# A change to a kernel

A Trainium2 kernel in raw Bass. Each change is traced through the code before it is run; then its result is given, and at the end why.

## The inputs

From the reference program:

~~~python
D_MODEL = 1024
BATCH = 1
SEQ = 1024
DEPTH = 1
D_MIX = D_MODEL
ROPE_THETA = 500000.0
Q_BLOCK = 128
NSA_HEADS = 8
NSA_KV_GROUPS = 2
NSA_HPG = NSA_HEADS // NSA_KV_GROUPS
NSA_HEAD_DIM = 64
NSA_ROPE_DIM = NSA_HEAD_DIM // 4
CMP_BLOCK = 32
CMP_STRIDE = 16
CMP_HIDDEN = 4 * NSA_HEAD_DIM
SLC_BLOCK = 64
SLC_TOPK = 16
WINDOW = 512
FORCE_SCORE = 1e9
MLA_HEADS = 8
MLA_NOPE_DIM = 64
MLA_ROPE_DIM = 32
MLA_V_DIM = 64
MLA_Q_RANK = 384
MLA_KV_RANK = 256
D_FF = 2816
ALPHA = (2.0 * DEPTH) ** 0.25
BETA = (8.0 * DEPTH) ** -0.25
N_MOD = 9
EPS = 1e-5
NSA_Q = NSA_HEADS * NSA_HEAD_DIM
NSA_KV = NSA_KV_GROUPS * NSA_HEAD_DIM
NSA_GATE = 3 * NSA_HEADS
IN_SIZES = [NSA_Q] + [NSA_KV] * 6 + [NSA_GATE, MLA_Q_RANK, MLA_KV_RANK, MLA_ROPE_DIM]
D_IN = sum(IN_SIZES)
kernel_name = "hymba_nsa_mla_macaron_deepnorm_adaln"
_drawn_inputs = setup_inputs
def setup_inputs(seed: int = 0) -> dict:
    key = jax.random.key(seed)
    ks = jax.random.split(key, 24)
    n = lambda k, shape, s: jax.random.normal(k, shape, jnp.float32) * s
    L = DEPTH
    return {
        "x": n(ks[0], (BATCH, SEQ, D_MODEL), 1.0),
        "c": n(ks[1], (BATCH, D_MODEL), 1.0),
        "w_ada": n(ks[2], (L, D_MODEL, N_MOD * D_MODEL), 0.25 * D_MODEL ** -0.5),
        "b_ada": n(ks[3], (L, N_MOD * D_MODEL), 0.01),
        "ln_g": 1.0 + n(ks[4], (L, 3, D_MODEL), 0.02),
        "ln_b": n(ks[5], (L, 3, D_MODEL), 0.02),
        "ffn1_wg": n(ks[6], (L, D_MODEL, D_FF), D_MODEL ** -0.5),
        "ffn1_wu": n(ks[7], (L, D_MODEL, D_FF), D_MODEL ** -0.5),
        "ffn1_wd": n(ks[8], (L, D_FF, D_MODEL), BETA * D_FF ** -0.5),
        "w_in": n(ks[9], (L, D_MODEL, D_IN), D_MODEL ** -0.5),
        "cmp_k_pos": n(ks[10], (L, CMP_BLOCK, NSA_HEAD_DIM), 0.02),
        "cmp_k_w1": n(ks[11], (L, CMP_BLOCK * NSA_HEAD_DIM, CMP_HIDDEN), (CMP_BLOCK * NSA_HEAD_DIM) ** -0.5),
        "cmp_k_w2": n(ks[12], (L, CMP_HIDDEN, NSA_HEAD_DIM), CMP_HIDDEN ** -0.5),
        "cmp_v_pos": n(ks[13], (L, CMP_BLOCK, NSA_HEAD_DIM), 0.02),
        "cmp_v_w1": n(ks[14], (L, CMP_BLOCK * NSA_HEAD_DIM, CMP_HIDDEN), (CMP_BLOCK * NSA_HEAD_DIM) ** -0.5),
        "cmp_v_w2": n(ks[15], (L, CMP_HIDDEN, NSA_HEAD_DIM), CMP_HIDDEN ** -0.5),
        "mla_q_norm": 1.0 + n(ks[16], (L, MLA_Q_RANK), 0.02),
        "mla_kv_norm": 1.0 + n(ks[17], (L, MLA_KV_RANK), 0.02),
        "mla_w_uq": n(ks[18], (L, MLA_Q_RANK, MLA_HEADS * (MLA_NOPE_DIM + MLA_ROPE_DIM)), MLA_Q_RANK ** -0.5),
        "mla_w_ukv": n(ks[19], (L, MLA_KV_RANK, MLA_HEADS * (MLA_NOPE_DIM + MLA_V_DIM)), MLA_KV_RANK ** -0.5),
        "w_out": n(ks[20], (L, D_MIX, D_MODEL), BETA * D_MIX ** -0.5),
        "ffn2_wg": n(ks[21], (L, D_MODEL, D_FF), D_MODEL ** -0.5),
        "ffn2_wu": n(ks[22], (L, D_MODEL, D_FF), D_MODEL ** -0.5),
        "ffn2_wd": n(ks[23], (L, D_FF, D_MODEL), BETA * D_FF ** -0.5),
    }
def setup_inputs(seed=0):
    import zlib
    import numpy as np
    out = dict(_drawn_inputs(seed))
    spreads = {}
    factors = {'b_ada': 7.767,
     'cmp_k_pos': 50.813,
     'cmp_k_w1': 3.713,
     'cmp_k_w2': 3.694,
     'cmp_v_pos': 64.0,
     'mla_q_norm': 8.0,
     'mla_kv_norm': 8.0}
    for name, (base, spread) in spreads.items():
        noise = np.random.default_rng([zlib.crc32(name.encode()), seed]).standard_normal(out[name].shape)
        drawn = base * np.exp(spread * noise) if base else spread * noise
        out[name] = __import__('jax').numpy.asarray(drawn.astype(out[name].dtype))
    for name, factor in factors.items():
        out[name] = (out[name] * factor).astype(out[name].dtype)
    return out
~~~

## The kernel

This version passes the check below. Parts that the changes do not touch are left out, as marked.

~~~python
from contextlib import ExitStack
import concourse.bass as bass
from concourse import mybir
F32 = mybir.dt.float32
F32R = mybir.dt.float32r
ALU = mybir.AluOpType
ACT = mybir.ActivationFunctionType
AX = mybir.AxisListType.X
P = 128
HALF = 512
T = 1024
D = 1024
TT = T // P
DC = D // P
# ... lines 15 to 18 left out
LATE = N_MOD - EARLY
ALPHA = 2.0 ** 0.25
EPS = 1e-5
HD = 64
HEADS = 8
GROUPS = 2
HPG = HEADS // GROUPS
# ... lines 26 to 28 left out
N_GATE = 3 * HEADS
# ... lines 30 to 33 left out
COL_KR = COL_CKV + KV_RANK
ROPE_N = 16
ROPE_M = 32
D_IN = COL_KR + ROPE_M
LATENTS = ((COL_CQ, Q_RANK), (COL_CKV, KV_RANK))
MD = HD + ROPE_M
# ... lines 40 to 45 left out
CMP_PAD = 64
CMP_STRIDE = 16
CMP_BLOCK = 32
CMP_PAIRS = CMP_BLOCK // 2
CMP_HIDDEN = 4 * HD
WINDOW_BLOCKS = 4
MASKED = -1e30
NO_KEY = -1e20
class Scope:
    finished = []
    def __init__(self, nc, stage, side="left"):
        self.nc, self.stage, self.side, self.stack, self.sems = nc, stage, side, ExitStack(), []
# ... lines 58 to 63 left out
    def sb(self, name, shape, dt=F32):
        return self.stack.enter_context(self.nc.sbuf_tensor(f"{self.stage}_{name}", shape, dt, side=self.side))
    def ps(self, name, shape):
        return self.stack.enter_context(self.nc.psum_tensor(f"{self.stage}_{name}", shape, F32))
    def sem(self, name):
        self.sems.append(self.nc.alloc_semaphore(f"{self.stage}_{name}"))
        return self.sems[-1]
    def block(self):
        return self.stack.enter_context(self.nc.Block())
def column_sums(pe, ones, part, vectors, cols, done):
    for at, n in enumerate(vectors):
# ... lines 75 to 91 stand in the diff
        plain = units[0][3] is None
        self.by_act = [plain or m % 4 == 0 for m in range(len(units))]
        self.made = [self.by_act[:m + 1].count(self.by_act[m]) for m in range(len(units))]
        self.bank_read = self.lo_done if plain else self.placed
    def bank(self, m):
        return self.tp[:, m % self.banks, :]
    def pe(self, pe, m):
        if m >= self.banks:
            pe.wait_ge(self.bank_read, m - self.banks + 1)
        for i, tile in enumerate(self.units[m][0]):
            t = pe.transpose(self.bank(m)[:, i * P:(i + 1) * P], tile, self.ident[:, :])
        t.then_inc(self.turned, 1)
    def act(self, act, m):
        tiles, hi, lo, scale, shift = self.units[m]
        u = self.u[:, m % self.SLOTS, :]
        act.wait_ge(self.turned, m + 1)
        if scale is None:
            act.activation(hi, self.bank(m), ACT.Copy).then_inc(self.hi_act, 1)
            return
        if m >= self.SLOTS:
            act.wait_ge(self.lo_done, m - self.SLOTS + 1)
        if shift is None:
            act.activation(u, self.bank(m), ACT.Copy, scale=scale).then_inc(self.placed, 1)
        else:
            act.activation(u, self.bank(m), ACT.Identity, scale=scale, bias=shift).then_inc(self.placed, 1)
# ... lines 117 to 119 left out
    def dve(self, dve, m):
        tiles, hi, lo, scale, shift = self.units[m]
# ... lines 122 to 129 left out
def row_units(x, scale, shift, u_hi, u_lo):
    units = []
# ... lines 132 to 137 left out
class Residual:
    def __init__(self, s, norm_rows):
        self.norm_rows = norm_rows
        self.ticks = s.sem("ticks")
        if norm_rows is not None:
            self.gain, self.offset = s.sb("gain", [P, D]), s.sb("offset", [P, D])
            self.rows_in = s.sem("rows_in")
    def load(self, sp):
        if self.norm_rows is not None:
            for place, rows in zip((self.gain, self.offset), self.norm_rows):
                sp.dma_start(place[:, :], rows.to_broadcast([P, D])).then_inc(self.rows_in, 16)
    def grow(self, dve, x_sb, i):
# ... lines 150 to 158 left out
    def ends(self, i):
        return i + 1 if self.norm_rows is None else 2 * i + 2
class Normalise:
    def __init__(self, s, x_sb, name=""):
        self.x_sb = x_sb
# ... lines 164 to 204 left out
        act.activation(x, x, ACT.Identity, scale=self.rstd[:, i:i + 1], bias=self.minus_mean[:, i:i + 1]).then_inc(self.normed, 1)
KC = DC // 2
BLEND = ("a11", "s2", "s3", "s1", "a12", "a22", "s4")
WEIGHTS = ("b11", "t2", "t3", "t1", "b21", "t4", "b22")
PRODUCTS = tuple(zip(BLEND, WEIGHTS, (0, 1, 2, 3, 0, 2, 3), (False,) * 4 + (True,) * 3))
PAIRS = FC // 2
# ... lines 211 to 218 left out
AT = {step: n for n, step in enumerate(STEP)}
STEPS = len(STEP)
RING, SLOTS, LANES = 5, 7, 4
# ... lines 222 to 236 left out
    return sum(32 if step_of(at)[0] in (P1, P4, P2) else 16 for at in range(q % SLOTS, q + 1, SLOTS))
# ... lines 238 to 254 left out
    opening = plain_list("0g00 0u00 1g00 1u00 0g01 0u01 1g01 0g10 0u10 1g10 1u10 1u01 0g11 0u11 1g11 1u11")
    quarters = (0, 1, 2, 3)
    slots = ("t1", "b11", "b21", "t4", "t2", "t3", "b22")
# ... lines 258 to 270 left out
    opening = plain_list("0g00 0u00 0g10 0u10 1g10 1u10 1g00 1u00 0g01 0u01 1g01 1u01 0g11 0u11 1g11 1u11")
    quarters = (0, 2, 1, 3)
    slots = WEIGHTS
# ... lines 274 to 294 left out
        self.nc, self.h_dram, self.ident, self.plan = nc, h_dram, ident, plan
        self.src = {"g": wg[0].rearrange("(c p) n -> p c n", p=P), "u": wu[0].rearrange("(c p) n -> p c n", p=P)}
        self.src_d = wd[0].rearrange("(f p) n -> f p n", p=P)
        self.banks = s.ps("banks", [P, 8, HALF])
        self.raw = {k: s.sb(f"raw_{k}", [P, DC, P]) for k in "gu"}
# ... lines 300 to 334 left out
        self.placed, self.turned = s.sem("placed"), s.sem("turned")
# ... lines 336 to 339 left out
        self.rounded, self.split = s.sem("rounded"), s.sem("split")
        self.made, self.copied, self.mixed = s.sem("made"), s.sem("copied"), s.sem("mixed")
        self.silu_done, self.h_made, self.h_out = s.sem("silu_done"), s.sem("h_made"), s.sem("h_out")
        self.gate_in = s.sem("gate_in")
# ... lines 344 to 348 left out
        self.taken, self.gated, self.drained = s.sem("taken"), s.sem("gated"), s.sem("drained")
# ... lines 350 to 359 left out
        last = 0
        for (g, w), at in SLOT.items():
# ... lines 362 to 367 left out
        if weight in half:
# ... lines 369 to 371 left out
    def load(self, sp, f):
        for k in "gu":
            sp.dma_start(self.raw[k][:, :, :], self.src[k][:, :, f * P:(f + 1) * P]).then_inc(self.raw_in[k], 16)
# ... lines 375 to 386 left out
        for half, place in places if f > 1 else places[::-1]:
# ... lines 388 to 420 left out
        at, k = divmod(m, KC)
# ... lines 422 to 428 left out
    def place(self, act, uf, m, scale, shift):
        at, k = divmod(m, KC)
        blk = self.plan.quarters[at]
        c = blk % 2 * KC + k
        act.wait_ge(self.turned, m + 1)
        act.activation(uf[:, blk, k, :], self.banks[:, self.plan.bank(m), :], ACT.Identity, scale=scale[:, c:c + 1],
                       bias=shift[:, c:c + 1]).then_inc(self.placed, 1)
# ... lines 436 to 479 left out
        a, _, bank, joins = next(p for p in PRODUCTS if p[1] == w)
# ... lines 481 to 570 left out
        out, gate = ((self.c12[:, :], self.silu_1[:, :]), (self.u3[:, f, :], self.c21[:, :]))[t]
# ... lines 572 to 610 left out
        h, w, done = self.slot(n)[:, 0:HALF], self.slot(n)[:, HALF:D], self.slot_sem(n)
# ... lines 612 to 624 left out
        done = self.pair_in[j % LANES]
# ... lines 626 to 634 left out
        done = self.sum_in[k % LANES]
# ... lines 636 to 694 left out
        for part in parts_of(n):
# ... lines 696 to 698 left out
        for at, part in enumerate(parts):
# ... lines 700 to 716 left out
        hi, lo = self.d_hi[n % RING], self.d_lo[n % RING]
        rows = slice(i * P, (i + 1) * P)
        for at, (h, w) in enumerate(((hi, hi), (hi, lo), (lo, hi))):
# ... lines 720 to 747 left out
        for at, p in COPIES:
# ... lines 749 to 778 left out
        cols = slice(e * HALF, (e + 1) * HALF)
# ... lines 780 to 813 left out
        norm_rows, c_col = begin.sb("norm_rows", [8 * DC, P]), begin.sb("c_col", [P, DC])
# ... lines 815 to 817 left out
    ffn.x_sb, ffn.gate, ffn.h_raw, ffn.gate_count, ffn.grown_by = x_sb, gate, h_raw, 1, TT
    ffn.slots = [ffn.raw[k][:, :, :].rearrange("p c n -> p (c n)") for k in "gu"] + [h_raw[:, :, :].rearrange("p a n -> p (a n)")]
    ffn.slots += [ffn.spare[:, :], ffn.gain_rows[:, :], ffn.offset_rows[:, :], part_late[:, 0, :]]
    b_cols = cols[:, 6 * DC:8 * DC]
    ps = ffn.banks[:, 0, :]
# ... lines 823 to 825 left out
    filled, silu_ready, rows_turned, cols_out = s.sem("filled"), s.sem("silu_ready"), s.sem("rows_turned"), s.sem("cols_out")
# ... lines 827 to 832 left out
    cols_summed, columns_out = s.sem("cols_summed"), s.sem("columns_out")
# ... lines 834 to 837 left out
    block = s.block()
# ... lines 839 to 841 left out
        for at, rows in ((0, ln_g[0].rearrange("n (c p) -> (n c) p", p=P)), (3 * DC, ln_b[0].rearrange("n (c p) -> (n c) p", p=P)),
                         (6 * DC, b_ada[:, 0:EARLY * D].rearrange("l (n p) -> (l n) p", p=P))):
# ... lines 844 to 1153 left out
def feed_forward_last(nc, weights, h_dram, x_rows, gate_dram, norm_rows, ident, x_early, x_sb, uf, gate, h_raw, rest, n, norm_cols, shift,
# ... lines 1155 to 1157 left out
    gain, offset = s.sb("gain", [P, DC]), s.sb("offset", [P, DC])
# ... lines 1159 to 1161 left out
    ffn.x_sb, ffn.gate, ffn.h_raw, ffn.gate_count, ffn.grown_by = x_sb, gate, h_raw, 16, 0
    ffn.slots = [ffn.raw[k][:, :, :].rearrange("p c n -> p (c n)") for k in "gu"] + [h_raw[:, :, :].rearrange("p a n -> p (a n)")]
    ffn.slots += [ffn.spare[:, :]] + [rest[:, m * D:(m + 1) * D] for m in range(3)]
    folded, offset_scaled, x_kept = s.sem("folded"), s.sem("offset_scaled"), s.sem("x_kept")
    g_row, b_row = out_rows[0]
    out_in, scaled, stored = s.sem("out_in"), s.sem("scaled"), s.sem("stored")
# ... lines 1168 to 1172 left out
    block = s.block()
# ... lines 1174 to 1348 left out
    def _(dve):
# ... lines 1350 to 1448 left out
        for i in range(TT // 2, TT):
# ... lines 1450 to 1465 left out
            for half in ([slice(0, D)] if i < TT - 1 else [slice(0, HALF), slice(HALF, D)]):
                dve.scalar_tensor_tensor(out=x[:, half], in0=x[:, half], scalar=final.rstd[:, i:i + 1], in1=b_row[:, half],
                                         op0=ALU.mult, op1=ALU.add).then_inc(finished, 1)
    @block.tensor
    def _(pe):
# ... lines 1471 to 1478 left out
        pe.wait_ge(mix.taken, 2 * TT)
# ... lines 1480 to 1482 left out
            ffn.turn(pe, x_early, uf, m)
        ffn.open_products(pe, 5, 6)
        for m in range(3 * KC, 4 * KC):
            ffn.turn(pe, x_early, uf, m)
        ffn.open_products(pe, 6, len(ffn.plan.opening))
        for f in range(2, FC):
            for w in WEIGHTS:
                ffn.product(pe, f, w)
# ... lines 1491 to 1544 stand in the diff
        self.width, self.gate_dram, self.begun, self.places = width, gate_dram, begun, places
        self.raw = places[0] if places else s.sb("w_raw", [P, self.SLOTS, width])
        self.landed = [s.sem(f"w_landed{k}") for k in range(self.SLOTS)]
        self.src = w_dram.rearrange("(c p) n -> p c n", p=P)
        if gate_dram is not None:
            self.gate = places[1] if places else s.sb("gate", [P, w_dram.shape[1]])
            self.gate_in = s.sem("gate_in")
        if begun:
            self.home(s)
    def home(self, s):
        if self.places:
            self.hi, self.lo = self.places[2:]
        else:
# ... lines 1558 to 1569 stand in the diff
    def ahead(self, sp):
        if self.gate_dram is not None:
# ... lines 1572 to 1594 stand in the diff
            elif c == slots - 1:
# ... lines 1596 to 1724 stand in the diff
        self.u_raw, self.u_hi, self.u_lo, self.out, self.reload = u_raw, u_hi, u_lo, out, reload
        with Scope(nc, stage) as s:
            self.acc = s.ps("acc", [P, TT, HALF])
            self.gated, self.hi_ready, self.split = s.sem("gated"), s.sem("hi_ready"), s.sem("split")
            self.used, self.row_done, self.taken = s.sem("used"), s.sem("row_done"), s.sem("taken")
            self.u_hi_done, self.u_split, self.x_back = s.sem("u_hi_done"), s.sem("u_split"), s.sem("x_back")
    def place(self, which, q):
        if DC <= q < DC + Chunks.SLOTS:
            return (self.hi_late, self.lo_late)[which][:, q - DC, :]
        return self.chunks.places[2 + which][:, q % Chunks.SLOTS, :]
    def landed(self, eng, q):
        eng.wait_ge(self.chunks.landed[q % Chunks.SLOTS], (q // Chunks.SLOTS + 1) * 16)
    def sp(self, sp):
        for q in range(Chunks.SLOTS, 2 * DC):
            sp.wait_ge(self.split, q - Chunks.SLOTS + 1)
            self.chunks.load(sp, q // DC, q % DC)
            if q == DC - 1:
                for i in range(TT):
                    sp.dma_start(self.out[:, i, :], self.reload[i * P:(i + 1) * P, :]).then_inc(self.x_back, 16)
    def act(self, act):
        slots = Chunks.SLOTS
        for q in range(2 * DC):
            if q < DC:
                act.activation(self.u_hi[:, :, q, :].rearrange("p a (i n) -> p a i n", n=P),
                               self.u_raw[q].rearrange("p (a i) n -> p a i n", a=2), ACT.Copy).then_inc(self.u_hi_done, 1)
# ... lines 1750 to 1757 left out
    def low(self, dve, q):
        raw = self.chunks.raw[:, q % Chunks.SLOTS, :]
        cols = slice(q // DC * HALF, (q // DC + 1) * HALF)
# ... lines 1761 to 1770 left out
    def take(self, dve, n, i):
        dve.wait_ge(self.row_done, n * TT + i + 1)
        at = self.out[:, i, n * HALF:(n + 1) * HALF]
        dve.tensor_tensor(at, at, self.acc[:, i, :], ALU.add).then_inc(self.taken, 1)
# ... lines 1775 to 1801 left out
        for first in (0, TT // 2):
# ... lines 1803 to 1808 left out
    sem, n = ticks
# ... lines 1810 to 1823 left out
    def __init__(self, s):
        self.tmp = s.sb("rope_tmp", [P, 4, (HEADS + GROUPS) * ROPE_N // 2])
        self.ticks = (s.sem("roped"), 0)
# ... lines 1827 to 1833 left out
    def __init__(self, s, name, heads, col, width):
        self.heads, self.col, self.width = heads, col, width
        self.tmp = s.sb(name + "_tmp", [P, 4, heads * ROPE_M // 2])
        self.ticks = (s.sem(name), 0)
# ... lines 1838 to 1840 left out
        at = h[:, i, self.col:self.col + self.heads * self.width].rearrange("p (h d) -> p h d", d=self.width)
        at = at[:, :, self.width - ROPE_M:self.width]
        self.ticks = rope_rows(eng, at, self.heads, half, cos, sin, self.tmp, self.ticks)
# ... lines 1844 to 1846 left out
        blocks = s.sb("blocks", [P, 2, CMP_PAIRS, GROUPS, CMP_PAD])
# ... lines 1848 to 1860 left out
        turned, moved_act, moved_dve = s.sem("turned"), s.sem("moved_act"), s.sem("moved_dve")
        hi_done, v_hi_done = s.sem("hi_done"), s.sem("v_hi_done")
        w2_in, pos_in, padded = s.sem("w2_in"), s.sem("pos_in"), s.sem("padded")
        placed, hid_done, gelu_done, out_done = s.sem("placed"), s.sem("hid_done"), s.sem("gelu_done"), s.sem("out_done")
        c_hi_done, gate_exped = s.sem("c_hi_done"), s.sem("gate_exped")
        eps_set, squared, rooted = s.sem("eps_set"), s.sem("squared"), s.sem("rooted")
        rope = RopeLatent(s, "rope_k", 1, COL_KR, ROPE_M)
        block = s.block()
# ... lines 1869 to 1925 left out
        def _(pool):
            pool.memset(blocks[:, :, :, :, N_CMP:CMP_PAD], 0.0).then_inc(padded, 1)
            for i in range(TT):
                rope.tile(pool, h, table, i)
# ... lines 1930 to 2003 left out
    def __init__(self, s, ident, ident_r, causal, window, compressed):
        self.ident, self.ident_r, self.causal, self.window, self.compressed = ident, ident_r, causal, window, compressed
        self.width = 2 * P + TT * CMP_PAD
        self.m = s.sb("m", [P, self.width])
        self.zeroed, self.cut = s.sem("zeroed"), s.sem("cut")
# ... lines 2009 to 2016 left out
        last = m[:, 2 * P:self.width].rearrange("p (i n) -> p i n", n=CMP_PAD)
        pool.affine_select(out=last, in_=last, compare_op=ALU.is_ge, fill=MASKED, base=1 - CMP_BLOCK,
                           pattern=[[P, TT], [-CMP_STRIDE, CMP_PAD]], channel_multiplier=1).then_inc(self.cut, 1)
    def dve(self, dve):
        m = self.m
        dve.tensor_copy(self.ident_r[:, :], self.ident[:, :])
        dve.wait_ge(self.cut, 3)
        dve.tensor_copy(self.causal[:, :], m[:, 0:P])
        dve.tensor_copy(self.window[:, :], m[:, P:2 * P])
        dve.tensor_copy(self.compressed[:, :, :], m[:, 2 * P:self.width].rearrange("p (i n) -> p i n", n=CMP_PAD))
class LatentWeights:
    def __init__(self, nc, s, w_uq, w_ukv, q_norm, kv_norm):
        self.nc = nc
        self.w_uq, self.w_ukv, self.q_norm, self.kv_norm = w_uq, w_ukv, q_norm, kv_norm
        self.uq = s.sb("uq", [P, Q_RANK // P, HEADS * MD])
        self.ukv = s.sb("ukv", [P, KV_RANK // P, HEADS * P])
        self.gain = s.sb("gain", [P, (Q_RANK + KV_RANK) // P])
        self.uq_in, self.ukv_in, self.gain_in = s.sem("uq_in"), s.sem("ukv_in"), s.sem("gain_in")
# ... lines 2035 to 2038 left out
        with self.nc.allow_non_contiguous_dma(reason="two norms' gains, one column each chunk"):
# ... lines 2040 to 2043 left out
        self.h, self.table, self.weights = h, table, weights
# ... lines 2045 to 2062 left out
            self.hi_ready, self.split = s.sem("hi_ready"), s.sem("split")
            self.v_done, self.v_hi_done, self.v_lo_done, self.q_done, self.q_taken = (
                s.sem(x) for x in ("v_done", "v_hi_done", "v_lo_done", "q_done", "q_taken"))
        self.chunks = [(weights.ukv, ukv_hi, ukv_lo, c, weights.ukv_in) for c in range(self.kv_chunks)]
# ... lines 2067 to 2078 left out
    def pool(self, pool):
        for n, (raw, hi, lo, c, landed) in enumerate(self.chunks):
            pool.wait_ge(self.hi_ready, n + 1)
            pool.tensor_tensor(lo[:, c, :], raw[:, c, :], hi[:, c, :].bitcast(F32), ALU.subtract).then_inc(self.split, 1)
# ... lines 2083 to 2515 left out
            def pe(self, pe, t, side):
                g, i = divmod(t, TT)
                for pair in range(2):
                    col = COL_Q + (g * HPG + 2 * pair) * HD
                    last = pe.transpose(side[:, pair * P:(pair + 1) * P], h[:, i, col:col + P], ident[:, :])
                return last
            def act(self, act, t, side):
                for rows, hi, lo in self.places(t, side):
                    last = act.activation(hi, rows, ACT.Copy, scale=NSA_SCALE)
                return last
            def dve(self, dve, t, side):
                for rows, hi, lo in self.places(t, side):
                    last = dve.scalar_tensor_tensor(out=lo, in0=rows, scalar=NSA_SCALE, in1=hi.bitcast(F32),
                                                    op0=ALU.mult, op1=ALU.subtract)
                return last
# ... lines 2531 to 2563 left out
            def act(self, act, group, out_ps, other):
                for own, here, there in self.halves(group, out_ps):
                    last = act.activation(other[own, 0:2 * P].rearrange("p (c q) -> p c q", c=2), there, ACT.Copy)
                return last
            def dve(self, dve, group, out_ps, other):
                g, i = group // TT, tiles[group % TT]
                for own, here, there in self.halves(group, out_ps):
                    at = h[own, i, COL_Q + g * HPG * HD:COL_Q + (g + 1) * HPG * HD].rearrange("p (c q) -> p c q", c=2)
                    last = dve.tensor_tensor(at, here, other[own, 0:2 * P].rearrange("p (c q) -> p c q", c=2), ALU.add)
                return last
# ... lines 2574 to 2620 left out
            def act(self, act, what, side):
                for rows, hi, lo in self.places(what, side):
                    last = act.activation(hi, rows, ACT.Copy)
                return last
            def dve(self, dve, what, side):
                for rows, hi, lo in self.places(what, side):
                    last = dve.tensor_tensor(lo, rows, hi.bitcast(F32), ALU.subtract)
                return last
# ... lines 2629 to 2643 left out
            def act(self, act, group, out_ps, other):
                head = group // 2
                own, far = slice(head % 2 * HD, (head % 2 + 1) * HD), slice((1 - head % 2) * HD, (2 - head % 2) * HD)
                return act.activation(other[own, :], out_ps[far, :], ACT.Copy)
            def dve(self, dve, group, out_ps, other):
                head, half = divmod(group, 2)
                own, col = slice(head % 2 * HD, (head % 2 + 1) * HD), LATENT_OUT[head // 2]
                at = h[own, 4 * half:4 * half + 4, col:col + P]
                return dve.tensor_tensor(at, out_ps[own, :].rearrange("p (r q) -> p r q", q=P),
                                         other[own, :].rearrange("p (r q) -> p r q", q=P), ALU.add)
# ... lines 2654 to 2657 left out
def together(nc, stage, parts):
    with Scope(nc, stage) as s:
        block = s.block()
        @block.sync
        def _(sp):
            for part in parts:
                part.sp(sp)
        @block.tensor
        def _(pe):
            for part in parts:
                part.pe(pe)
        @block.scalar
        def _(act):
            for part in parts:
                part.act(act)
        @block.vector
        def _(dve):
            for part in parts:
                part.dve(dve)
        @block.gpsimd
        def _(pool):
            for part in parts:
                part.pool(pool)
# ... lines 2681 to 2684 left out
def layer(nc, x, c, w_ada, b_ada, ln_g, ln_b, ffn1_wg, ffn1_wu, ffn1_wd, w_in, cmp_k_pos, cmp_k_w1, cmp_k_w2,
# ... lines 2686 to 2688 left out
    gate_dram = nc.dram_tensor("gate_rows", [2, D], F32, kind="Internal").ap()
    x_dram = nc.dram_tensor("x_rows", [T, D], F32, kind="Internal").ap()
    norm_rows = lambda n: (ln_g[0, n:n + 1, :], ln_b[0, n:n + 1, :])
    h_dram = [nc.dram_tensor(f"hidden{n}", [FC, P, T], F32, kind="Internal").ap() for n in range(2)]
    x_rows = nc.dram_tensor("x_normed", [T, D], F32, kind="Internal").ap()
    with Scope(nc, "all") as a, Scope(nc, "far", side="right") as far:
        a.sb("base", [P, 32])
        ident = a.sb("ident", [P, P])
        ones = a.sb("ones", [P, P])
        table = far.sb("table", [P, TT, ROPE_N + ROPE_M])
        shift = far.sb("shift", [P, 3, DC])
        scale = far.sb("scale", [P, 3, DC])
        silu_c = far.sb("silu_c", [P, DC])
        cols = far.sb("cols", [P, 8 * DC])
        norm_cols = cols[:, 0:6 * DC].rearrange("p (a n c) -> p a n c", a=2, n=3)
        x_out = a.sem("x_out")
        with ExitStack() as h_alive:
            with Scope(nc, "cmp_w", side="right") as early:
                cmp_w1 = early.sb("w1", [P, 2, CMP_PAIRS, CMP_HIDDEN])
            with Scope(nc, "mix_in", side="right") as r:
                with Scope(nc, "late") as t:
# ... lines 2710 to 2714 left out
                    part_late = t.sb("part_late", [P, LATE, D])
                    with Scope(nc, "ada") as w:
                        ada = w.sb("rows", [P, 2, D])
                    with Scope(nc, "ffn1") as w:
                        gate, h_raw = w.sb("gate", [P, D]), w.sb("h_raw", [P, 2, HALF])
                        feed_forward_first(nc, c, w_ada, b_ada, ln_g, ln_b, x, rope_table, (ffn1_wg, ffn1_wu, ffn1_wd), h_dram[0],
                                           ident, ones, table, shift[:, 0, :], scale[:, 0, :], silu_c, cols, part_late, x_early,
                                           x_early, early_w, early_part, uf, ada, gate, h_raw, w, shift, scale)
                    r.sb("x", [P, TT, D])
                    x_sb = x_early
# ... lines 2725 to 2732 stand in the diff
                window = m.sb("window", [P, P], F32R)
                compressed = m.sb("compressed", [P, TT, CMP_PAD], F32R)
                gates = m.sb("gates", [P, TT, N_GATE])
                cmp_in = [m.sem(f"cmp_in{n}") for n in range(2)]
# ... lines 2737 to 2745 stand in the diff
                k_lo = b.sb("k_lo", [P, 2, GROUPS, T], F32R)
                v = b.sb("v", [P, 2, GROUPS, TT, P], F32R)
                kc_hi = b.sb("kc_hi", [P, GROUPS, CMP_PAD], F32R)
                kc_lo = b.sb("kc_lo", [P, GROUPS, CMP_PAD], F32R)
                vc = b.sb("vc", [P, GROUPS, P], F32R)
                rstd = b.sb("rstd", [P, 2, TT])
                b.sb("base", [P, 48])
                with Scope(nc, "cmp_w_kept", side="right") as kept:
# ... lines 2754 to 2765 left out
            split = h_alive.enter_context(Scope(nc, "split"))
# ... lines 2767 to 2772 left out
            chunks = Chunks(split, w_out[0], HALF, gate_dram[0:1, :], places=places)
# ... lines 2774 to 2790 left out
            with Scope(nc, "mix_out", side="right") as r:
                x_sb = r.sb("x", [P, TT, D])
                u_hi = r.sb("u_hi", [P, 2, DC, HALF], F32R)
                u_lo = r.sb("u_lo", [P, 2, DC, HALF], F32R)
            mix = ProjectOut(nc, "out", chunks, hi_late, [h[:, :, col:col + P] for col in heads_out], u_hi, u_lo, x_sb, x_dram)
        with Scope(nc, "ffn2") as w:
            with Scope(nc, "plain2") as p:
                uf = p.sb("u", [P, 4, KC, HALF])
            gate, h_raw = w.sb("gate", [P, D]), w.sb("h_raw", [P, 2, HALF])
# ... lines 2800 to 2827 left out
~~~

## The check

Each version is built for the chip and then run in the instruction-level simulator with its race detector on. The run must end, and the outputs must be finite and agree with the reference within bounds. A version can fail by a data race, a semaphore race, a deadlock, NaN or inf, wrong values, a read of memory that it has not written, or a refusal by the build. The simulator fills memory that was never written with NaN and refuses most reads of bytes that still belong to an earlier tile.

## Change 1, to the kernel above

~~~diff
--- before.py
+++ after.py
@@ -75,17 +75,11 @@
         for cc in range(DC):
             last = pe.matmul(cols[:, at, cc:cc + 1], part[:, n, cc * P:(cc + 1) * P], ones[:, 0:1], start=True, stop=True)
     last.then_inc(done, 1)
-def row_sums(pe, ones, part, vectors, rows, done):
-    for at, n in enumerate(vectors):
-        for h in range(2):
-            last = pe.matmul(rows[0:1, at, h * HALF:(h + 1) * HALF], ones[:, 0:1],
-                             part[:, n, h * HALF:(h + 1) * HALF], start=True, stop=True)
-    last.then_inc(done, 1)
 class Turn:
     SLOTS = 4
-    def __init__(self, s, banks, units, ident):
+    def __init__(self, s, banks, units, ident, home=None):
         self.banks, self.units, self.ident = banks, units, ident
-        self.u = s.sb("u", [P, self.SLOTS, HALF])
+        self.u = home if home is not None else s.sb("u", [P, self.SLOTS, HALF])
         self.tp = s.ps("tp", [P, banks, HALF])
         self.turned, self.placed, self.lo_done = s.sem("turned"), s.sem("placed"), s.sem("lo_done")
         self.hi_act, self.hi_dve = s.sem("hi_act"), s.sem("hi_dve")
@@ -1491,54 +1485,6 @@
         for m in range(STEPS - len(LAST_STEPS)):
             ffn.step(pe, m)
         ffn.last_steps(pe)
-def norm_turn(nc, stage, x_sb, n, norm_cols, shift, scale, ident, u_hi, u_lo, chunks, ones, part_late, gate_dram, shifts, scales):
-    with Scope(nc, stage) as s:
-        gain = s.sb("gain", [P, DC])
-        offset = s.sb("offset", [P, DC])
-        folded, offset_scaled = s.sem("folded"), s.sem("offset_scaled")
-        gate = s.sb("gate", [P, 2, D])
-        rows = s.ps("rows", [P, 2, D])
-        cols = s.ps("cols", [P, 2, DC])
-        cols_summed, cols_out = s.sem("cols_summed"), s.sem("cols_out")
-        rows_summed, gate_made, gate_out = s.sem("rows_summed"), s.sem("gate_made"), s.sem("gate_out")
-        turn = Turn(s, 3, row_units(x_sb, gain, offset, u_hi, u_lo), ident)
-        units = range(len(turn.units))
-        block = s.block()
-        @block.sync
-        def _(sp):
-            chunks.ahead(sp)
-            sp.wait_ge(gate_made, 2)
-            sp.dma_start(gate_dram.unsqueeze(0), gate[0:1, :, :]).then_inc(gate_out, 16)
-            sp.wait_ge(gate_out, 16)
-        @block.tensor
-        def _(pe):
-            for m in units:
-                turn.pe(pe, m)
-            row_sums(pe, ones, part_late, (3, 6), rows, rows_summed)
-            column_sums(pe, ones, part_late, (4, 5), cols, cols_summed)
-        @block.scalar
-        def _(act):
-            act.wait_ge(folded, 2)
-            for m in units:
-                turn.act(act, m)
-            for c in range(chunks.SLOTS):
-                chunks.make_hi(act, c)
-            act.wait_ge(rows_summed, 1)
-            for v, part in enumerate((1.0, 0.5)):
-                act.activation(gate[0:1, v, :], rows[0:1, v, :], ACT.Copy, scale=part, bias=part).then_inc(gate_made, 1)
-            act.wait_ge(cols_summed, 1)
-            act.activation(shifts[:, 2, :], cols[:, 0, :], ACT.Identity).then_inc(cols_out, 1)
-            act.activation(scales[:, 2, :], cols[:, 1, :], ACT.Identity, bias=ones[:, 0:1]).then_inc(cols_out, 1)
-        @block.vector
-        def _(dve):
-            dve.tensor_tensor(gain[:, :], norm_cols[:, 0, n, :], scale, ALU.mult).then_inc(folded, 1)
-            dve.tensor_tensor(offset[:, :], norm_cols[:, 1, n, :], scale, ALU.mult).then_inc(offset_scaled, 1)
-            dve.wait_ge(offset_scaled, 1)
-            dve.tensor_tensor(offset[:, :], offset[:, :], shift, ALU.add).then_inc(folded, 1)
-            for m in units:
-                turn.dve(dve, m)
-            for c in range(chunks.SLOTS):
-                chunks.make_lo(dve, c)
 class Chunks:
     SLOTS = 4
     def __init__(self, s, w_dram, width, gate_dram=None, begun=False, places=None):
@@ -1558,12 +1504,6 @@
             self.hi = s.sb("w_hi", [P, self.SLOTS, HALF], F32R)[:, :, 0:self.width]
             self.lo = s.sb("w_lo", [P, self.SLOTS, HALF], F32R)[:, :, 0:self.width]
         self.hi_ready, self.split = s.sem("hi_ready"), s.sem("split")
-    def make_hi(self, act, c):
-        act.wait_ge(self.landed[c], 16)
-        act.activation(self.hi[:, c, :], self.raw[:, c, :], ACT.Copy).then_inc(self.hi_ready, 1)
-    def make_lo(self, dve, c):
-        dve.wait_ge(self.hi_ready, c + 1)
-        dve.tensor_tensor(self.lo[:, c, :], self.raw[:, c, :], self.hi[:, c, :].bitcast(F32), ALU.subtract).then_inc(self.split, 1)
     def load(self, sp, n, c):
         k = c % self.SLOTS
         sp.dma_start(self.raw[:, k, :], self.src[:, c, bass.ds(n * self.width, self.width)]).then_inc(self.landed[k], 16)
@@ -1572,23 +1512,32 @@
             sp.dma_start(self.gate[:, :], self.gate_dram.to_broadcast(list(self.gate.shape))).then_inc(self.gate_in, 16)
         for c in range(self.SLOTS):
             self.load(sp, 0, c)
-def project(nc, stage, chunks, blocks, u_hi, u_lo, out, out_in=None, beside=None, u_raw=None, reload=None, ahead=None):
-    slots, width, gated_too = chunks.SLOTS, chunks.width, chunks.gate_dram is not None
+def project_in(nc, stage, chunks, blocks, x_sb, n_norm, norm_cols, shift, scale, ident, ones, part_late, gate_dram, shifts, scales,
+               u_hi, u_lo, out, far, turn_home, norm_rows, x_dram, x_out, table, masks_of, ahead):
+    slots, width = chunks.SLOTS, chunks.width
     raw, landed = chunks.raw, chunks.landed
     with Scope(nc, stage) as s:
-        if not chunks.begun:
-            chunks.home(s)
         hi, lo, hi_ready, split = chunks.hi, chunks.lo, chunks.hi_ready, chunks.split
-        if beside is not None:
-            x_sb, norm_rows, x_dram, x_out, table, masks_of = beside
-            masks = Masks(s, *masks_of)
-            residual = Residual(s, norm_rows)
-            rope = RopeSparse(s)
+        masks = Masks(s, *masks_of)
+        residual = Residual(s, norm_rows)
+        rope = RopeSparse(s)
+        gain, offset = s.sb("norm_gain", [P, DC]), s.sb("norm_offset", [P, DC])
+        gate = s.sb("gate", [P, 2, DC])
+        with Scope(nc, stage + "_turn") as t:
+            t.ps("products", [P, TT // 2, HALF])
+            turn = Turn(t, 3, row_units(x_sb, gain, offset, u_hi, u_lo), ident, turn_home)
+            cols = t.ps("cols", [P, 4, DC])
         acc = s.ps("acc", [P, TT, HALF])
-        gated = s.sem("gated")
+        folded, offset_scaled = s.sem("folded"), s.sem("offset_scaled")
+        cols_summed, gate_made, gate_out, cols_out = s.sem("cols_summed"), s.sem("gate_made"), s.sem("gate_out"), s.sem("cols_out")
         used, row_done, taken = s.sem("used"), s.sem("row_done"), s.sem("taken")
-        u_hi_done, u_split = s.sem("u_hi_done"), s.sem("u_split")
         block = s.block()
+        units = len(turn.units)
+        opening = [(kind, c) for c in range(DC) for kind in ("unit", "weight")] + [("unit", m) for m in range(DC, units)]
+        def place(which, n, c):
+            if isinstance(n, int) and n == 0 and c >= slots:
+                return far[which][:, c - slots, :]
+            return (hi, lo)[which][:, c % slots, :]
         def wait_slot_used(eng, n, c):
             if c >= slots:
                 eng.wait_ge(used, n * (DC - 1) + c - slots + 1)
@@ -1596,129 +1545,145 @@
                 eng.wait_ge(row_done, n * TT)
             else:
                 eng.wait_ge(used, (n - 1) * (DC - 1) + c + slots + 1)
-        def steps(eng, one, begun=False):
-            if not begun:
-                one(0)
-            if blocks > 2:
-                with eng.Fori(1, blocks - 1) as n:
-                    one(n)
+        def later_blocks(eng, one):
+            with eng.Fori(1, blocks - 1) as n:
+                one(n)
             one(blocks - 1)
-        later = lambda n, c: not isinstance(n, int) or n > 0 or c >= slots
-        def per_block(split_chunk, take):
-            def one(n):
-                for c in range(slots, DC):
-                    split_chunk(n, c)
-                more = not isinstance(n, int) or n < blocks - 1
-                if more:
-                    for c in range(slots - 1):
-                        split_chunk(n + 1, c)
-                take(n)
-                if more:
-                    split_chunk(n + 1, slots - 1)
-            return one
         @block.sync
         def _(sp):
             def load(n, first=0):
                 for c in range(first, DC):
                     sp.wait_ge(split, n * DC + c - slots + 1)
                     chunks.load(sp, n, c)
+            chunks.ahead(sp)
             load(0, slots)
-            if reload is not None:
-                for i in range(TT):
-                    sp.dma_start(out[:, i, :], reload[i * P:(i + 1) * P, :]).then_inc(out_in[0], 16)
-            if beside is not None:
-                residual.load(sp)
-                for i in range(TT):
-                    sp.wait_ge(residual.ticks, residual.ends(i))
-                    sp.dma_start(x_dram[i * P:(i + 1) * P, :], x_sb[:, i, :]).then_inc(x_out, 16)
-                sp.wait_ge(x_out, 16 * TT)
-                ahead(sp, 0)
-            steps(sp, load, True)
-            if beside is not None:
-                ahead(sp, 1)
+            residual.load(sp)
+            sp.wait_ge(gate_made, 2)
+            with nc.allow_non_contiguous_dma(reason="two gates, one column each chunk"):
+                for v in range(2):
+                    sp.dma_start(gate_dram[v].rearrange("(c p) -> p c", p=P), gate[:, v, :]).then_inc(gate_out, 16)
+            for i in range(TT):
+                sp.wait_ge(residual.ticks, residual.ends(i))
+                sp.dma_start(x_dram[i * P:(i + 1) * P, :], x_sb[:, i, :]).then_inc(x_out, 16)
+            sp.wait_ge(x_out, 16 * TT)
+            ahead(sp, 0)
+            later_blocks(sp, load)
+            ahead(sp, 1)
+            sp.wait_ge(gate_out, 32)
         @block.gpsimd
         def _(pool):
-            if beside is not None:
-                masks.pool(pool)
+            masks.pool(pool)
         @block.scalar
         def _(act):
             def make_hi(n, c):
                 k = c % slots
-                if u_raw is not None and n == 0:
-                    act.activation(u_hi[:, c, :].rearrange("p (i q) -> p i q", q=P), u_raw[c], ACT.Copy).then_inc(u_hi_done, 1)
-                if not gated_too:
-                    act.wait_ge(landed[k], (n * 2 + c // slots) * 16 + 16)
+                act.wait_ge(landed[k], (n * 2 + c // slots) * 16 + 16)
+                if not isinstance(n, int) or n > 0:
+                    wait_slot_used(act, n, c)
+                act.activation(place(0, n, c), raw[:, k, :], ACT.Copy).then_inc(hi_ready, 1)
+            def take(n, tiles):
+                for i in tiles:
+                    act.wait_ge(row_done, n * TT + i + 1)
+                    act.activation(out[:, i, bass.ds(n * width, width)], acc[:, i, 0:width], ACT.Copy).then_inc(taken, 1)
+            act.wait_ge(folded, 2)
+            for kind, m in opening:
+                if kind == "unit":
+                    turn.act(act, m)
                 else:
-                    act.wait_ge(gated, n * DC + c + 1)
-                if later(n, c):
-                    wait_slot_used(act, n, c)
-                act.activation(hi[:, k, :], raw[:, k, :], ACT.Copy).then_inc(hi_ready, 1)
-            def take(n):
-                if not gated_too:
-                    for i in range(TT):
-                        act.wait_ge(row_done, n * TT + i + 1)
-                        act.activation(out[:, i, bass.ds(n * width, width)], acc[:, i, 0:width],
-                                       ACT.Copy).then_inc(taken, 1)
-            if not chunks.begun:
-                for c in range(slots):
-                    make_hi(0, c)
-            steps(act, per_block(make_hi, take))
+                    make_hi(0, m)
+                if kind == "weight" and m == 1:
+                    act.wait_ge(cols_summed, 1)
+                    for v, part in enumerate((1.0, 0.5)):
+                        act.activation(gate[:, v, :], cols[:, v, :], ACT.Copy, scale=part, bias=part).then_inc(gate_made, 1)
+                    act.activation(shifts[:, 2, :], cols[:, 2, :], ACT.Identity).then_inc(cols_out, 1)
+                    act.activation(scales[:, 2, :], cols[:, 3, :], ACT.Identity, bias=ones[:, 0:1]).then_inc(cols_out, 1)
+            take(0, range(TT // 2))
+            for c in range(slots - 1):
+                make_hi(1, c)
+            take(0, range(TT // 2, TT))
+            make_hi(1, slots - 1)
+            def one(n):
+                for c in range(slots, DC):
+                    make_hi(n, c)
+                more = not isinstance(n, int) or n < blocks - 1
+                if more:
+                    for c in range(slots - 1):
+                        make_hi(n + 1, c)
+                take(n, range(TT))
+                if more:
+                    make_hi(n + 1, slots - 1)
+            later_blocks(act, one)
         @block.vector
         def _(dve):
             def make_lo(n, c):
-                k = c % slots
-                if gated_too:
-                    dve.wait_ge(landed[k], (n * 2 + c // slots) * 16 + 16)
-                    dve.tensor_tensor(raw[:, k, :], raw[:, k, :], chunks.gate[:, bass.ds(n * width, width)],
-                                      ALU.mult).then_inc(gated, 1)
-                if u_raw is not None and n == 0:
-                    dve.wait_ge(u_hi_done, c + 1)
-                    dve.tensor_tensor(u_lo[:, c, :].rearrange("p (i q) -> p i q", q=P), u_raw[c],
-                                      u_hi[:, c, :].bitcast(F32).rearrange("p (i q) -> p i q", q=P), ALU.subtract).then_inc(u_split, 1)
                 dve.wait_ge(hi_ready, n * DC + c + 1)
-                dve.tensor_tensor(lo[:, k, :], raw[:, k, :], hi[:, k, :].bitcast(F32), ALU.subtract).then_inc(split, 1)
-                if beside is not None and isinstance(n, int) and c >= slots:
-                    for i in range(2 * (c - slots), 2 * (c - slots) + 2):
-                        if n == 0:
-                            residual.grow(dve, x_sb, i)
-                        else:
-                            if i == 0:
-                                dve.wait_ge(taken, n * TT)
+                dve.tensor_tensor(place(1, n, c), raw[:, c % slots, :], place(0, n, c).bitcast(F32), ALU.subtract).then_inc(split, 1)
+            dve.tensor_tensor(gain[:, :], norm_cols[:, 0, n_norm, :], scale, ALU.mult).then_inc(folded, 1)
+            dve.tensor_tensor(offset[:, :], norm_cols[:, 1, n_norm, :], scale, ALU.mult).then_inc(offset_scaled, 1)
+            dve.wait_ge(offset_scaled, 1)
+            dve.tensor_tensor(offset[:, :], offset[:, :], shift, ALU.add).then_inc(folded, 1)
+            for kind, m in opening:
+                if kind == "unit":
+                    turn.dve(dve, m)
+                else:
+                    make_lo(0, m)
+            dve.wait_ge(cols_summed, 1)
+            masks.dve(dve)
+            dve.wait_ge(turn.turned, units)
+            for i in range(TT):
+                residual.grow(dve, x_sb, i)
+                if i == TT - 3:
+                    for c in range(slots - 1):
+                        make_lo(1, c)
+            make_lo(1, slots - 1)
+            def one(n):
+                for c in range(slots, DC):
+                    make_lo(n, c)
+                    if isinstance(n, int):
+                        if c == slots:
+                            dve.wait_ge(taken, n * TT)
+                        for i in range(2 * (c - slots), 2 * (c - slots) + 2):
                             rope.tile(dve, out, table, i)
-            def take(n):
-                if gated_too:
-                    if n == 0:
-                        dve.wait_ge(*out_in)
-                    for i in range(TT):
-                        dve.wait_ge(row_done, n * TT + i + 1)
-                        at = out[:, i, bass.ds(n * width, width)]
-                        dve.tensor_tensor(at, at, acc[:, i, 0:width], ALU.add).then_inc(taken, 1)
-            if gated_too:
-                dve.wait_ge(chunks.gate_in, 16)
-            if beside is not None:
-                masks.dve(dve)
-            if not chunks.begun:
-                for c in range(slots):
-                    make_lo(0, c)
-            steps(dve, per_block(make_lo, take))
+                if not isinstance(n, int) or n < blocks - 1:
+                    for c in range(slots):
+                        make_lo(n + 1, c)
+            later_blocks(dve, one)
         @block.tensor
         def _(pe):
+            def rows(n, c, tiles):
+                for i in tiles:
+                    if c == 0 and (not isinstance(n, int) or n > 0):
+                        pe.wait_ge(taken, (n - 1) * TT + i + 1)
+                    for m, (u, which) in enumerate(((u_hi, 0), (u_hi, 1), (u_lo, 0))):
+                        last = pe.matmul(acc[:, i, 0:width], u[:, c, i * P:(i + 1) * P], place(which, n, c),
+                                         start=(c == 0 and m == 0), stop=(c == DC - 1 and m == 2))
+                    if c == DC - 1:
+                        last.then_inc(row_done, 1)
+                return last
+            for m in range(3):
+                turn.pe(pe, m)
+            column_sums(pe, ones, part_late, (3, 6, 4, 5), cols, cols_summed)
+            for c in range(DC):
+                pe.wait_ge(split, c + 1)
+                pe.wait_ge(turn.lo_done, c + 1)
+                rows(0, c, range(TT // 2))
+                for m in range(3 + 2 * c, min(5 + 2 * c, units)):
+                    turn.pe(pe, m)
+            pe.wait_ge(turn.placed, units)
+            pe.wait_ge(gate_made, 2)
+            pe.wait_ge(cols_out, 2)
+            for c in range(DC):
+                pe.wait_ge(turn.lo_done, DC + c + 1)
+                last = rows(0, c, range(TT // 2, TT))
+                if c < DC - 1:
+                    last.then_inc(used, 1)
             def one(n):
                 for c in range(DC):
                     pe.wait_ge(split, n * DC + c + 1)
-                    if u_raw is not None and n == 0:
-                        pe.wait_ge(u_split, c + 1)
-                    for i in range(TT):
-                        if c == 0 and later(n, 0):
-                            pe.wait_ge(taken, (n - 1) * TT + i + 1)
-                        for m, (u, w) in enumerate(((u_hi, hi), (u_hi, lo), (u_lo, hi))):
-                            last = pe.matmul(acc[:, i, 0:width], u[:, c, i * P:(i + 1) * P], w[:, c % slots, :],
-                                             start=(c == 0 and m == 0), stop=(c == DC - 1 and m == 2))
-                        if c == DC - 1:
-                            last.then_inc(row_done, 1)
+                    last = rows(n, c, range(TT))
                     if c < DC - 1:
                         last.then_inc(used, 1)
-            steps(pe, one)
+            later_blocks(pe, one)
 class ProjectOut:
     def __init__(self, nc, stage, chunks, hi_late, u_raw, u_hi, u_lo, out, reload):
         self.chunks, self.hi_late, self.lo_late = chunks, hi_late, None
@@ -2725,8 +2690,6 @@
                     u_hi = r.sb("u_hi", [P, DC, T], F32R)
                     u_lo = r.sb("u_lo", [P, DC, T], F32R)
                     chunks = Chunks(r, w_in[0], D_IN // 4, begun=True)
-                    norm_turn(nc, "norm1", x_sb, 0, norm_cols, shift[:, 1, :], scale[:, 1, :], ident, u_hi, u_lo,
-                              chunks, ones, part_late, gate_dram, shift, scale)
                 m = h_alive.enter_context(Scope(nc, "masks"))
                 ident_r = m.sb("ident_r", [P, P], F32R)
                 causal = m.sb("causal", [P, P], F32R)
@@ -2737,9 +2700,14 @@
                 def load_cmp(sp, kv):
                     sp.dma_start(cmp_w1[:, kv, :, :],
                                  (cmp_k_w1, cmp_v_w1)[kv][0].rearrange("(a p) n -> p a n", p=P)).then_inc(cmp_in[kv], 16)
+                with Scope(nc, "h_far") as t:
+                    under_h = t.sb("h", [P, TT, D_IN], F32R)
                 h = h_alive.enter_context(Scope(nc, "h")).sb("h", [P, TT, D_IN])
-                project(nc, "in", chunks, 4, u_hi, u_lo, h, beside=(x_sb, norm_rows(0), x_dram, x_out, table,
-                                                                    (ident, ident_r, causal, window, compressed)), ahead=load_cmp)
+                quarter = D_IN // 4
+                project_in(nc, "in", chunks, 4, x_sb, 0, norm_cols, shift[:, 1, :], scale[:, 1, :], ident, ones, part_late, gate_dram,
+                           shift, scale, u_hi, u_lo, h, [under_h[:, 0:4, n * quarter:(n + 1) * quarter] for n in (2, 3)],
+                           h[:, 4:8, 2 * quarter:2 * quarter + HALF], norm_rows(0), x_dram, x_out, table,
+                           (ident, ident_r, causal, window, compressed), load_cmp)
             clear_semaphores(nc)
             with Scope(nc, "sparse") as b:
                 k_hi = b.sb("k_hi", [P, 2, GROUPS, T], F32R)
~~~

### Trace

1. Inventory.
 - Hunk 1 removes `row_sums` and gives `Turn` an optional `home` for its `u` buffer.
 - Hunk 2 removes `norm_turn`; its block and its semaphores go with it.
 - Hunk 3 removes `make_hi`/`make_lo` from `Chunks`.
 - Hunk 4 turns `project` into `project_in`. New small SBUF tiles: `norm_gain`, `norm_offset`, `gate` [P,2,8]. PSUM: `products` (4 banks), `tp` (3) and `cols` (1), freed and covered by `acc` (8). New places for weight chunks (`far`), and new waits on sync, scalar, vector and tensor.
 - Hunks 5 and 6 move the call after the "late" scope, allocate `under_h` under `h`, and pass `far` and `turn_home`.

2. Constants. `D_IN` is 512+768+24+384+256+32 = 1976, so `width` is 494; `blocks` is 4, `slots` 4, `DC` 8, `TT` 8. Sixteen units of four transposes cover 8 by 8 tiles. `opening` is unit 0, weight 0, … unit 7, weight 7, then units 8 to 15.

3. PSUM. Do `acc` tiles meet `tp` or `cols` too early? The inner scope occupies eight banks in allocation order, so tiles 0 to 3 lie on `products`, 4 to 6 on `tp` and 7 on `cols`. The first pass writes tiles 0 to 3 only. The second is behind `pe.wait_ge(turn.placed, units)`, `gate_made` 2 and `cols_out` 2, which cover the scalar reads of `tp` and `cols`. Each accumulating tile has its own bank, so a `start` cannot clear another group's bits. This closes.

4. PE transposes in the opening. Units 0 to 2 go first; then `range(3 + 2 * c, min(5 + 2 * c, units))` gives 3,4 at c=0, 9,10 at c=3, 15 at c=6 and none at c=7. All 16 are issued once. At chunk c, `lo_done` c+1 needs unit c, already turned. Unit m waits for `placed` m-2, which scalar reaches in opening order. No cycle here.

5. Column gates. `column_sums` with `(3, 6, 4, 5)` puts element c*128+p of each vector at partition p, column c. `gate_dram[v].rearrange("(c p) -> p c", p=P)` writes it back in that order. Both stores share `gate_out` and the only wait is for the full 32. As the Trainium skill says in "DMA: Bandwidth & Descriptors", only the full count means all data landed, so this wait is sound.

6. `far` and `turn_home`. The far hi columns are 988:1482 and lo 1482:1976, both in rows 0:4; the turn buffer is rows 4:8, columns 988:1500. Block 0 output goes to columns 0:494 and block 1 to 494:988, so neither touches them. Block 2 output waits for `row_done` above 16, after every block 0 matmul. Rope waits for `taken` 24. These overlaps are ordered.

7. `part_late` and `x_sb`. `part_late` belongs to the "late" scope, closed before the call. Could new tiles cover it before `column_sums` reads it? Some of the allocations ahead of it are left out. The waits `act.wait_ge(cols_summed, 1)` after weight 1 and `dve.wait_ge(cols_summed, 1)` before `masks.dve` guard the far and mask writes. No finding can be stated for the remainder.

8. Block 0 weight loads. `chunks.ahead(sp)` loads chunks 0 to 3, leaving each `landed[k]` at 16. `load(0, slots)` waits for `split` 1 to 4 and loads chunks 4 to 7, leaving each at 32. Scalar's `(n * 2 + c // slots) * 16 + 16` asks for 16 then 32. `far` holds chunks 4 to 7, so no slot wait is needed. Block 0 closes.

9. Block 1 on scalar. After `take(0, range(TT // 2))` comes `make_hi(1, 0)`, which waits for `landed[0]` at (2+0)*16+16 = 48. Who supplies the third 16? Only `load(1)`, inside `later_blocks(sp, load)`; `ahead(sp, 0)` is `load_cmp`, which increments `cmp_in`. `make_hi(1, 0)` also waits for `used` 5, which PE supplies in the second pass.

10. What precedes `later_blocks` on sync? After the two gate stores, in order:
 - `for i in range(TT): sp.wait_ge(residual.ticks, residual.ends(i))`, each with its store of row i;
 - `sp.wait_ge(x_out, 16 * TT)`;
 - `ahead(sp, 0)`.
 With `norm_rows` present, `ends(i)` is 2i+2, so row 7 requires `ticks` 16. The ticks come from `residual.grow` on vector. The body of `grow` is left out, but `ends` gives two ticks a row: row 5 ends at 12, row 7 at 16. The store of row i relies on that value as row i's completion.

11. Vector's order after the opening. The loop runs `residual.grow(dve, x_sb, i)` for i = 0 to 5. At `if i == TT - 3`, i is 5, and `make_lo(1, 0)` is issued inside the loop, before `grow` 6 and 7. Its first instruction is `dve.wait_ge(hi_ready, n * DC + c + 1)`, which is 9. Block 0 gives `hi_ready` 8; the ninth is scalar's `make_hi(1, 0)`.

12. The circle:
 - Vector waits for `hi_ready` 9 with `ticks` at 12.
 - Scalar waits for `landed[0]` 48 with the semaphore at 32, so it never issues that `make_hi`.
 - Sync stores rows 0 to 5, then waits for `ticks` 14 for row 6, before the block 1 load.
 - `ticks` 13 and above need `grow` 6, behind vector's wait.

13. Can another route break it? PE needs nothing from block 1 in its second pass and finishes block 0, so `used` reaches 7 and `row_done` 8; then it waits for `split` 9. The pool engine only makes masks. No other statement increments `landed`. Each engine's stream runs its waits in program order, so vector cannot pass its wait to reach `grow` 6. In the old code all eight grows sat in `make_lo(0, 4)` to `make_lo(0, 7)`, before any block 1 `make_lo`, so this circle was absent.

14. Other places. The block 1 slot waits are stricter than needed: slot c was last used by block 0 chunk c, while scalar waits for `used` c+5. The added small SBUF tiles come to 128 bytes a partition, and the removed "norm1" tiles were larger. No illegal operand appears.

15. Weighing. The circle of steps 9 to 12 is certain on every schedule, because it rests on program order alone. The `part_late` lifetime is only a possibility and its offset was not worked out. The forecast is a run that stops with vector, scalar and sync waiting on one another at the start of block 1.

Verdict before the run: it deadlocks (chance of passing: 4 in 100).

### Result

The version deadlocked.

~~~text
DeadlockException: Deadlock detected!
simulate(): machine quiescent with 13 timeline(s) still parked — deadlock:
  Core 0: ACT waits for SP, SP waits for DVE, DVE waits for ACT.
  The program has branches, so an instruction said to be still to come may never run.
  Core 0: ACT is stuck at I-7494 (EventSemaphore, just before kernel.py:1583): mix_in_w_landed0 (Sem221) is 32 and must be >= 48. SP I-7321 (DMACopy, kernel.py:1509) would add 16, but comes 7 instructions after I-7302, where SP is stuck; 3 more instructions would add to it.
  Core 0: SP is stuck at I-7302 (DMACopy, kernel.py:1567): in_ticks (Sem231) is 12 and must be >= 14. DVE I-7798 (TensorScalarPtr, kernel.p
~~~

## Trying a fix

Steps 9 to 12 already found this circle. ACT's `mix_in_w_landed0` at 32, needing 48, is step 9's missing block 1 load; SP's `in_ticks` at 12, needing 14, is row 6's store in step 10. DVE's wait, cut from the message, is step 11's `make_lo(1, 0)`.

~~~diff
--- before.py
+++ after.py
@@ -1633,8 +1633,6 @@
             for i in range(TT):
                 residual.grow(dve, x_sb, i)
-                if i == TT - 3:
-                    for c in range(slots - 1):
-                        make_lo(1, c)
-            make_lo(1, slots - 1)
+            for c in range(slots):
+                make_lo(1, c)
             def one(n):
                 for c in range(slots, DC):
~~~

All eight `grow` calls now precede `make_lo(1, 0)`, so `ticks` can reach 16, SP stores every row and issues block 1's loads, and `landed[0]` reaches 48. Those loads need only `split` 5 to 8, which block 0 supplies; `used` 5 to 7 and `row_done` 8 come from PE without DVE. No space or count changes. The main risk is a fault in blocks 1 to 3 or at hidden offsets, which the stop concealed. Chance of passing: 84 in 100.

The patched version passed the check.

The run confirms that the version ends and agrees with the reference; it was not run on a chip. The patch cures the fault. On DVE it moves three low parts from before the last two `grow` calls to after them. Two phrases of the forecast are too wide: "need only `split` 5 to 8" holds for chunks 0 to 3, since chunks 4 to 7 need 9 to 12; "without DVE" overlooks DVE's opening work, which PE needs.

## Why change 1 failed

What decides is the order in the code, because each queue meets its waits in program order. Before the change, the low parts that ran beside the `grow` calls needed block 0 chunks alone, and `load(0, slots)` stood ahead of the row stores on SP. A chip would hang too (not run); the Trainium skill's "Debugging Trainium Hangs" names an unsatisfiable set of semaphore waits as a cause.

The trace in hindsight. The forecast before the run was right, and steps 9 to 12 decided it. Step 1 is false in "Hunks 5 and 6 move the call": the diff has seven hunks, and those are 6 and 7; the new waits it lists under hunk 4 are in hunk 5. The call of `project` already stood after the "late" scope; what moves there is the work of `norm_turn`. Step 14 is false for slot 3 in "scalar waits for `used` c+5": that slot takes the branch that waits for `row_done` 8; c+5 holds for slots 0 to 2. The body of `grow` is left out, so two ticks a row was inferred from `ends`; the message's count agrees with it. Step 7 left the lifetime of `part_late` open; the patched version keeps those lines, so the simulator has no objection there.

To carry over. When work that waits is moved ahead of other items on one engine, follow its wait back through every producer that feeds it, and check that no queue on the way waits first for an item now placed behind it.
